# A change to a kernel

A Trainium2 kernel in raw Bass. Each change is traced through the code before it is run; then its result is given, and at the end why.

## The inputs

From the reference program:

~~~python
D_MODEL = 1024
BATCH = 1
SEQ = 1024
DEPTH = 1
RET_HEADS = 4
RET_DK = 128
RET_DV = 256
RET_CHUNK = 128
NSA_HEADS = 8
NSA_KV_GROUPS = 2
NSA_GROUP_HEADS = NSA_HEADS // NSA_KV_GROUPS
NSA_DK = 64
CMP_BLOCK = 32
CMP_STRIDE = 16
CMP_HIDDEN = 256
SEL_BLOCK = 64
SEL_TOPK = 8
WINDOW = 512
D_FF = 2816
CONV_W = 3
EPS = 1e-6
NEG = -1e30
FORCE = 1e9
IN_SIZES = (RET_HEADS * RET_DK, RET_HEADS * RET_DK, RET_HEADS * RET_DV, RET_HEADS * RET_DV,
            NSA_HEADS * NSA_DK,
            NSA_KV_GROUPS * NSA_DK, NSA_KV_GROUPS * NSA_DK, NSA_KV_GROUPS * NSA_DK,
            NSA_KV_GROUPS * NSA_DK, NSA_KV_GROUPS * NSA_DK, NSA_KV_GROUPS * NSA_DK,
            3 * NSA_HEADS, D_MODEL, D_MODEL)
N_IN = sum(IN_SIZES)
_first_inputs = first_inputs
_narrow_inputs = first_inputs
D_MIX = D_MODEL
D_RWKV = D_MIX // 2
D_S5 = D_MIX - D_RWKV
RWKV_HEAD = 64
N_RWKV_HEADS = D_RWKV // RWKV_HEAD
LORA_W = 64
LORA_A = 64
LORA_G = 128
S5_CH = 16
S5_STATE = 64
def setup_inputs(seed=0):
    out = dict(first_inputs(seed))
    for name, value in second_inputs(seed + 1).items():
        if name != "x":
            out[name + "_2"] = value
    return out
def setup_inputs(seed=0):
    import zlib
    import numpy as np
    out = dict(_drawn_inputs(seed))
    spreads = {}
    factors = {'cmp_b1_v': 3.581,
     'b_ada_2': 8.0,
     'rw_w2_2': 8.0,
     'rw_a0_2': 8.0,
     'rw_a2_2': 4.957,
     'rw_k_k_2': 23.07,
     'rw_k_a_2': 7.902,
     'rw_lnx_w_2': 32.166,
     'rw_lnx_b_2': 200.0,
     's5_a_re_2': 64.0,
     's5_a_im_2': 64.0,
     's5_log_dt_2': 64.0,
     's5_b_re_2': 64.0,
     's5_b_im_2': 64.0,
     's5_c_re_2': 64.0,
     's5_c_im_2': 64.0,
     's5_b_glu_2': 28.746,
     's5_gain_2': 24.631}
    for name, (base, spread) in spreads.items():
        noise = np.random.default_rng([zlib.crc32(name.encode()), seed]).standard_normal(out[name].shape)
        drawn = base * np.exp(spread * noise) if base else spread * noise
        out[name] = __import__('jax').numpy.asarray(drawn.astype(out[name].dtype))
    for name, factor in factors.items():
        out[name] = (out[name] * factor).astype(out[name].dtype)
    return out
~~~

## The kernel

This version passes the check below. Parts that the changes do not touch are left out, as marked.

~~~python
from contextlib import ExitStack, contextmanager
import numpy as np
import concourse.bass as bass
from concourse import mybir
P = 128
F32 = mybir.dt.float32
F32R = mybir.dt.float32r
ACT = mybir.ActivationFunctionType
ALU = mybir.AluOpType
AX = mybir.AxisListType.X
S = 1024
D = 1024
# ... lines 13 to 45 left out
    def at(self, name, kib, shape, dtype=F32):
# ... lines 47 to 64 left out
class Steps:
    def __init__(self, eng, sem, base=0):
        self.eng, self.sem, self.base, self.n = eng, sem, base, 0
    def do(self, ins):
        self.n += 1
        ins.then_inc(self.sem, 1)
        return ins
    def wait(self):
        self.eng.wait_ge(self.sem, self.base + self.n)
    def link(self, ins):
        self.do(ins)
        self.wait()
# ... lines 77 to 148 left out
    last = None
# ... lines 150 to 152 left out
        last = tile_products(nc, acc, w_hi, w_lo, hi, lo, k, k_tiles, w_cols)
# ... lines 154 to 180 left out
class FirstTiles:
# ... lines 182 to 189 left out
        self.rows = [mem.at(f"prm_rows{r}", 193 + 0.5 * r, [P, P]) for r in range(PRM_ROWS)]
# ... lines 191 to 228 left out
    def dve_part(self, dve, s, normed, rows_ps):
        nc, env, stats = self.nc, self.env, self.stats
        steps = Steps(dve, s["start_step"])
# ... lines 232 to 302 left out
def rms_programs(nc, mem, env, block, s, tot, name, at, tails, act_middle=None, ready_sums=None):
    xT, ones, ident = env["xT"], env["ones"], env["ident"]
    sq = [mem.at(f"{name}_sq{b}", at + 4 * b, [P, S]) for b in range(2)]
    sums = ready_sums or mem.at(f"{name}_sums", at + 8, [P, S])
    compact = mem.at(f"{name}_compact", at + 12, [P, NT])
    row = mem.at(f"{name}_row", at + 13, [NT, P])
# ... lines 309 to 327 left out
    def _(dve):
# ... lines 329 to 336 left out
        steps = Steps(dve, s["norm_step"])
# ... lines 338 to 361 left out
        self.sums = sums
    def programs(self, block, s, tot, at, act_middle=None):
# ... lines 364 to 404 left out
class TwoNorms(SplitNorm):
    LAST_LOW = KD - 1
    SEMS = "total root_done diag_done rstd_done norm_step hi_done lo_done first_low mid_done modulated "
    def programs(self, block, s, tot, other, at):
# ... lines 409 to 443 left out
        def _(dve):
            steps = Steps(dve, s["norm_step"])
# ... lines 446 to 462 left out
def norm_out(nc, mem, env, name, gain, out, sums):
# ... lines 464 to 466 left out
    rows = [mem.at(f"{name}_rows{i}", 128 + 4 * i, [P, D]) for i in range(NT)]
# ... lines 468 to 470 left out
    with phase(nc, mem, "gains_ready total norm_step root_done stored turned0 turned1 turned2 read0 read1 read2 ", banks) as (block, s, ps):
# ... lines 472 to 486 left out
        def _(dve):
            for k in range(KD):
                nc.vector.tensor_scalar(diag[k][:], ident[:], prm[:, gain + k:gain + k + 1], None, ALU.mult).then_inc(s["gains_ready"], 1)
            steps = Steps(dve, s["norm_step"])
# ... lines 491 to 519 left out
class Modulation:
    SEMS = "ada_in0 ada_in1 ada_step ada_part ada_summed ada_taken "
    def __init__(self, nc, mem, env, name, w_ada, first, count, raw_at, part_at):
        self.nc, self.prm, self.ones, self.w_ada, self.first, self.count = nc, env["prm"], env["ones"], w_ada, first, count
        self.raw = [mem.at(f"{name}_ada_raw{i}", a, [P, KD, ADA_W]) for i, a in enumerate(raw_at)]
        self.part = [mem.at(f"{name}_ada_part{i}", part_at + 2 * i, [P, ADA_W]) for i in range(2)]
# ... lines 526 to 530 left out
    def weigh(self, dve, s, i):
        nc, n = self.nc, len(self.raw)
        raw, part = self.raw[i % n], self.part[i % 2]
# ... lines 534 to 537 left out
        steps = Steps(dve, s["ada_step"], (KD - 1) * i)
        steps.link(nc.vector.tensor_scalar(part[:], raw[:, 0, :], factor(0), None, ALU.mult))
        for k in range(1, KD):
            last = nc.vector.scalar_tensor_tensor(out=part[:], in0=raw[:, k, :], scalar=factor(k), in1=part[:], op0=ALU.mult, op1=ALU.add)
# ... lines 542 to 544 left out
    def column_sums(self, pe, s, i, banks):
# ... lines 546 to 548 left out
        for j in range(ADA_W // P):
            last = self.nc.tensor.matmul(banks[:, i % 2, j:j + 1], self.part[i % 2][:, j * P:(j + 1) * P], self.ones[:, 0:1], start=True, stop=True)
# ... lines 551 to 692 left out
PAIR_SLOTS = 7
A11_B11, S1_T1, S2_T2, A12_B21, S3_T3, A22_T4, S4_B22 = range(PAIR_SLOTS)
# ... lines 695 to 710 left out
def feed_forward(nc, mem, env, name, up, down, kind, norm, sums, spill, xsave, gate=None):
# ... lines 712 to 718 left out
    a_hi = mem.at(f"{name}_ahi", 168, [P, PAIR_SLOTS, 4, P], F32R)
    a_lo = mem.at(f"{name}_alo", 182, [P, PAIR_SLOTS, 4, P], F32R)
    a_sum = mem.at(f"{name}_asum", 182, [P, PAIR_SLOTS, 4, P])
    s4 = mem.at(f"{name}_s4", 196, [P, 4, P])
# ... lines 723 to 729 left out
    d_row = [mem.at(f"{name}_drow{r}", a, [P, D]) for r, a in enumerate(row_at)]
    w_ring = [40 + 4 * i for i in range(W_RING)] + [8, 12]
    g_ring = [96 + 4 * i for i in range(G_RING)] + [16, 20]
    w_hi = [mem.at(f"{name}_whi{i}", a, [P, HALF], F32R) for i, a in enumerate(w_ring)]
    w_lo = [mem.at(f"{name}_wlo{i}", a + 2, [P, HALF], F32R) for i, a in enumerate(w_ring)]
    w_sum = [mem.at(f"{name}_wsum{i}", a + 2, [P, HALF]) for i, a in enumerate(w_ring)]
    g_hi = [mem.at(f"{name}_ghi{i}", a, [P, HALF], F32R) for i, a in enumerate(g_ring)]
    g_lo = [mem.at(f"{name}_glo{i}", a + 2, [P, HALF], F32R) for i, a in enumerate(g_ring)]
    g_raw = [mem.at(f"{name}_graw{i}", a + 2, [P, HALF]) for i, a in enumerate(g_ring)]
    g_t = mem.at(f"{name}_gt", 26, [P, 3, HALF])
    sq = [[mem.at(f"{name}_sq{i}{b}", 194 + 4 * i + 2 * b, [P, HALF]) for b in range(2)] for i in range(len(sums))]
    ring = lambda i: (i - 2) % W_RING if i >= 2 else W_RING + i
    turn = lambda i: (i - 2) // W_RING + 1 if i >= 2 else 1
    ROWS = half_rows()
    row_index = {rc: m for m, rc in enumerate(ROWS)}
    piece = lambda r, h: d_row[r][:, h * HALF:(h + 1) * HALF]
    tile_of = lambda p: p // 2 + HF * (p % 2)
    LAST = FT - 1
    names = ("raw_in0 raw_in1 x_saved total norm_step root_done diag_low diag_high rstd_done mid_done modulated b_high b_low_v b_low_p "
             "t1_made t2_made t3_made t4_made t_high t_low t3_low "
             "high0 high1 high3 high4 high5 high6 low0 low1 low3 low4 low5 low6 s12_made s3_made s4_made front_done first_done "
             "done0 done1 done2 done3 done4 done5 done6 s1_done u2_done u3_done c11_read c12_read c21_read c22_read "
             "vector_step conv_done activated g_made gt_step gt_made g_stored0 g_stored1 t_stored "
             "w_high w_low g_high g_low s_step s_made uses_done bank_done down_read x_back00 x_back01 x_back10 x_back11 "
             "square_done sum_done ")
    names += " ".join(f"row_in{i}" for i in range(ROW_SEMS)) + " " + " ".join(f"g_in{i}" for i in range(G_RING + 2)) + " "
    with phase(nc, mem, names, [(f"bk{i}", [P, NH, HALF], F32) for i in range(4)]) as (block, s, ps):
        bank = lambda i: ps[f"bk{i // 2}"][:, i % 2, :]
        tot = ps["bk3"]
        rstd = tot[:].rearrange("p h t -> p (h t)")
        a0, b0 = ps["bk0"], ps["bk1"]
        bank_a, bank_b, bank_c = (lambda p, i=i: bank(4 * (p % 2) + i) for i in range(3))
        spare = 3
        halves = lambda k: slice(A11_B11, A22_T4 + 1, 5) if k < 4 else slice(A12_B21, S4_B22 + 1, 3)
        quarter = [[h[:, 4 * r:4 * r + 4, t * HALF:(t + 1) * HALF] for t in range(2)] for r in range(2)]
        T1, T2, T3, T4 = quarter[0][0], quarter[1][1], quarter[0][1], quarter[1][0]
        def part(p, n, r):
            return raw[p % 2][n][:, 4 * r:4 * r + 4, :]
        @block.sync
        def _(sp):
            def load_pair(p):
                q = p % 2
                if p >= 2:
                    sp.wait_ge(s["low5"], p - 1)
                    sp.wait_ge(s["high5"], p - 1)
                    if p >= 3:
                        sp.wait_ge(s["s4_made"], p - 2)
# ... lines 777 to 781 left out
            def store_gated(p):
# ... lines 783 to 785 left out
                sp.wait_ge(s["gt_made"], e + 1)
# ... lines 787 to 789 left out
                sp.dma_start(spill[e, 4:7].rearrange("s p c -> p s c"), g_t[:]).then_inc(s["t_stored"], 16)
            def load_row(m):
                r, h = ROWS[m]
                if r == 0 and h == 0:
                    sp.wait_ge(s["low5"], LAST)
                    sp.wait_ge(s["high5"], LAST)
                    sp.wait_ge(s["s4_made"], LAST - 1)
                    sp.wait_ge(s["s3_made"], LAST - 1)
                elif r == 2 and h == 0:
                    sp.wait_ge(s["low5"], FT)
                    sp.wait_ge(s["high5"], FT)
                    sp.wait_ge(s["s4_made"], LAST)
# ... lines 802 to 808 left out
            def load_step(i):
# ... lines 810 to 819 left out
                sp.wait_ge(s["t_stored"], 16 * (e + 1))
# ... lines 821 to 838 left out
            for i in range(8, N_STEP):
                load_step(i)
                if i == 10:
                    sp.wait_ge(s["g_stored0"], 16 * HF)
                    sp.wait_ge(s["g_stored1"], 16 * HF)
                    sp.wait_ge(s["t_stored"], 16 * HF)
                if i in X_BACK:
                    k, t = X_BACK[i]
                    c = slice(t * HALF, (t + 1) * HALF)
                    sp.dma_start(xT[:, k:k + 4, c], xsave[:, k:k + 4, c]).then_inc(s[f"x_back{k // 4}{t}"], 16)
        @block.gpsimd
        def _(pool):
            def low(slot, source, count):
                pool.wait_ge(s[f"high{slot}"], count)
                nc.gpsimd.tensor_tensor(a_lo[:, slot], source, a_hi[:, slot], ALU.subtract).then_inc(s[f"low{slot}"], 1)
            low(A11_B11, part(0, 0, 0), 1)
            low(S4_B22, part(0, 1, 0), 1)
            low(A12_B21, part(0, 0, 1), 1)
            low(A22_T4, part(0, 1, 1), 1)
            for k in range(1, KD, 2):
                pool.wait_ge(s["b_high"], k + 1)
                nc.gpsimd.tensor_tensor(b_lo[:, halves(k), k % 4, :], h[:, k, :].rearrange("p (h t) -> p h t", h=NH),
                                        b_hi[:, halves(k), k % 4, :], ALU.subtract).then_inc(s["b_low_p"], 1)
            low(A11_B11, part(1, 0, 0), 2)
            low(A12_B21, part(1, 0, 1), 2)
            low(A22_T4, part(1, 1, 1), 2)
            low(A11_B11, part(2, 0, 0), 3)
            for p in range(2, FT):
                low(A12_B21, part(p, 0, 1), p + 1)
                if p < LAST:
                    low(A11_B11, part(p + 1, 0, 0), p + 2)
                low(A22_T4, part(p, 1, 1), p + 1)
        @block.tensor
        def _(pe):
            def norm_sums():
                for i in range(NT):
                    last = nc.tensor.matmul(tot[:, 0, i:i + 1], in_sums[:, i * P:(i + 1) * P], ones[:, 0:1], start=True, stop=True)
                last.then_inc(s["total"], 1)
                for half, made in enumerate(("diag_low", "diag_high")):
                    pe.wait_ge(s[made], 1 if half == 0 else NT // 2)
                    nc.tensor.matmul(tot[:, half, :], ones[:], diag[:, half * NT // 2:(half + 1) * NT // 2, :],
                                     start=True, stop=True).then_inc(s["rstd_done"], 1)
            def passes(out, w, x_slots, k, first, last, reopened=False):
                for i, (wt, xt) in enumerate(((a_hi, b_hi), (a_hi, b_lo), (a_lo, b_hi))):
                    for o, x in zip(out, x_slots):
                        ins = nc.tensor.matmul(o, wt[:, w, k, :], xt[:, x, k, :], start=first and i == 0, stop=last and i == 2,
                                               skip_group_check=reopened)
                return ins
# ... lines 887 to 905 left out
            def p1(p):
                pe.wait_ge(s["low0"], p + 1)
                if p == 2:
                    pe.wait_ge(s["conv_done" if kind == "conv" else "activated"], 1)
# ... lines 910 to 912 left out
            def p5(p):
                pe.wait_ge(s["low1"], p)
                if p == 1:
                    pe.wait_ge(s["t_low"], 1)
                if p == 2:
                    pe.wait_ge(s["g_made"], 1)
                if p >= 3:
                    pe.wait_ge(s["c12_read"], p - 2)
                product(S1_T1, bank_c(p), True)
            def p6(p):
# ... lines 923 to 925 left out
                product(S2_T2, bank_a(p), False)
# ... lines 927 to 947 left out
            def down_product(i, n):
# ... lines 949 to 955 left out
                out = bank(4 * BANK_SET[q] + n)
# ... lines 957 to 997 left out
        def _(act):
            def high(slot, source, count):
                nc.scalar.activation(a_hi[:, slot], source, ACT.Copy).then_inc(s[f"high{slot}"], 1)
            def first_high():
                act.wait_ge(s["raw_in0"], 32)
                high(A11_B11, part(0, 0, 0), 1)
                high(S4_B22, part(0, 1, 0), 1)
                high(A12_B21, part(0, 0, 1), 1)
                high(A22_T4, part(0, 1, 1), 1)
            def high_11(p):
# ... lines 1008 to 1012 left out
                high(A11_B11, part(p, 0, 0), p + 1)
            def high_sums(p):
                act.wait_ge(s["s12_made"], p)
                nc.scalar.activation(a_hi[:, S1_T1:S2_T2 + 1], a_sum[:, S1_T1:S2_T2 + 1], ACT.Copy).then_inc(s["high1"], 1)
            def high_12(p):
# ... lines 1018 to 1021 left out
                high(A12_B21, part(p, 0, 1), p + 1)
            def high_22(p):
# ... lines 1024 to 1027 left out
                high(A22_T4, part(p, 1, 1), p + 1)
            def high_s3(p):
                act.wait_ge(s["s3_made"], p)
                high(S3_T3, a_sum[:, S3_T3], p)
            def high_s4(p):
                act.wait_ge(s["s4_made"], p)
# ... lines 1034 to 1037 left out
                high(S4_B22, s4[:], p + 1)
# ... lines 1039 to 1056 left out
            def activate(p):
                out = g_out[p % 2]
                if p >= 2:
                    act.wait_ge(s[f"g_stored{p % 2}"], 16 * (p // 2))
                    act.wait_ge(s["gt_made"], p // 2)
                if kind == "conv":
                    act.wait_ge(s["conv_done"], p + 1)
                    nc.scalar.activation(out[:], out[:], ACT.Gelu_apprx_tanh).then_inc(s["activated"], 1)
                elif p == 0:
                    act.wait_ge(s["first_done"], 1)
                    nc.scalar.activation(out[:].rearrange("p (h t) -> p h t", h=NH), a0[:], ACT.Silu).then_inc(s["activated"], 1)
                else:
                    act.wait_ge(s["c12_read"], p)
                    nc.scalar.activation(out[:], a_out[:], ACT.Silu).then_inc(s["activated"], 1)
# ... lines 1071 to 1088 left out
            def squares(q, n):
                k, half = TARGET[q][0] + n, TARGET[q][1]
                m = 4 * sum(COMPLETES[0:q]) + n
                act.wait_ge(s["down_read"], 4 * q + n + 1)
                if m >= 2:
                    act.wait_ge(s["sum_done"], len(sums) * (m - 1))
                for i, (g, _) in enumerate(sums):
                    by = {} if g is None else dict(scale=prm[:, g + k:g + k + 1])
                    nc.scalar.activation(sq[i][n % 2][:], xT[:, k, half * HALF:(half + 1) * HALF], ACT.Square, **by).then_inc(s["square_done"], 1)
            act.wait_ge(s["norm_step"], 2)
            nc.scalar.activation(compact[:], compact[:], ACT.Sqrt).then_inc(s["root_done"], 1)
            act.wait_ge(s["root_done"], 1)
            for i in range(NT // 2, NT):
                nc.scalar.activation(diag[:, i, :], ident[:], ACT.Copy, scale=compact[:, i:i + 1]).then_inc(s["diag_high"], 1)
            first_high()
            for k in range(KD):
                act.wait_ge(s["mid_done"], k + 1)
                if scale is not None:
                    nc.scalar.activation(h[:, k, :], h[:, k, :], ACT.Identity, bias=prm[:, shift + k:shift + k + 1],
                                         scale=prm[:, scale + k:scale + k + 1]).then_inc(s["modulated"], 1)
                    act.wait_ge(s["modulated"], k + 1)
                nc.scalar.activation(b_hi[:, halves(k), k % 4, :], h[:, k, :].rearrange("p (h t) -> p h t", h=NH), ACT.Copy).then_inc(s["b_high"], 1)
            high_11(1)
            high_t(S1_T1, T1, "t1_made")
            high_12(1)
            high_sums(1)
            high_t(S2_T2, T2, "t2_made")
            copy_s1(1)
            high_t(S3_T3, T3, "t3_made")
            high_s3(1)
            high_11(2)
            high_22(1)
            copy_u2(1)
            high_s4(1)
            activate(0)
            high_t(A22_T4, T4, "t4_made")
            high_12(2)
            copy_u3(1)
            high_sums(2)
            for p in range(1, FT):
                if p >= 2:
                    high_s4(p)
                    activate(p - 1)
                    copy_u2(p)
                    if p < LAST:
                        high_sums(p + 1)
                        high_12(p + 1)
                    else:
                        high_step(0)
# ... lines 1138 to 1157 left out
        def _(dve):
            steps = Steps(dve, s["vector_step"])
            down_steps = Steps(dve, s["s_step"])
            tt = nc.vector.tensor_tensor
            def norm_and_low():
                dve.wait_ge(s["total"], 1)
                norm_steps = Steps(dve, s["norm_step"])
                norm_steps.link(nc.vector.tensor_scalar(compact[:], tot[:, 0, 0:NT], 1.0 / D, EPS, ALU.mult, ALU.add))
                norm_steps.do(nc.vector.reciprocal(compact[:], compact[:]))
                dve.wait_ge(s["root_done"], 1)
                tt(diag[:, 0:NT // 2, :], ident[:].rearrange("p (o c) -> p o c", o=1).broadcast_to([P, NT // 2, P]),
                   compact[:, 0:NT // 2].rearrange("p (i o) -> p i o", o=1).broadcast_to([P, NT // 2, P]), ALU.mult).then_inc(s["diag_low"], 1)
                dve.wait_ge(s["rstd_done"], 2)
                for k in range(KD):
                    if k == KD - 1:
                        dve.wait_ge(s["x_saved"], 16)
                    if gain is None:
                        tt(h[:, k, :], xT[:, k, :], rstd, ALU.mult).then_inc(s["mid_done"], 1)
                    else:
                        nc.vector.scalar_tensor_tensor(out=h[:, k, :], in0=xT[:, k, :], scalar=prm[:, gain + k:gain + k + 1], in1=rstd,
                                                       op0=ALU.mult, op1=ALU.mult).then_inc(s["mid_done"], 1)
                    if k % 2:
                        low_b(k - 1)
            def low_b(k):
                dve.wait_ge(s["b_high"], k + 1)
                tt(b_lo[:, halves(k), k % 4, :], h[:, k, :].rearrange("p (h t) -> p h t", h=NH), b_hi[:, halves(k), k % 4, :],
                   ALU.subtract).then_inc(s["b_low_v"], 1)
            def low_t(slot, t, count):
                dve.wait_ge(s["t_high"], count)
                tt(b_lo[:, slot], t, b_hi[:, slot], ALU.subtract).then_inc(s["t_low"], 1)
            def make_t1_t3_t2():
                dve.wait_ge(s["b_low_p"], 4)
                dve.wait_ge(s["b_low_v"], 4)
                tt(T1, quarter[0][1], quarter[0][0], ALU.subtract).then_inc(s["t1_made"], 1)
                tt(T3, quarter[1][1], quarter[0][1], ALU.subtract).then_inc(s["t3_made"], 1)
                dve.wait_ge(s["t1_made"], 1)
                tt(T2, quarter[1][1], T1, ALU.subtract).then_inc(s["t2_made"], 1)
            def make_t4():
                dve.wait_ge(s["first_done"], 1)
                dve.wait_ge(s["t2_made"], 1)
                tt(T4, quarter[1][0], T2, ALU.subtract).then_inc(s["t4_made"], 1)
            def make_s1_s2_s4(p):
                dve.wait_ge(s[f"raw_in{p % 2}"], 32 * (p // 2 + 1))
                if p >= 2:
                    dve.wait_ge(s["done2"], p - 1)
                    dve.wait_ge(s["low6"], p)
                steps.link(tt(a_sum[:, S1_T1], part(p, 1, 0), part(p, 1, 1), ALU.add))
                tt(a_sum[:, S2_T2], a_sum[:, S1_T1], part(p, 0, 0), ALU.subtract).then_inc(s["s12_made"], 1)
                dve.wait_ge(s["s12_made"], p)
                tt(s4[:], part(p, 0, 1), a_sum[:, S2_T2], ALU.subtract).then_inc(s["s4_made"], 1)
            def low_s1_s2(p):
                dve.wait_ge(s["high1"], p)
                dve.wait_ge(s["s4_made"], p)
                tt(a_lo[:, S1_T1:S2_T2 + 1], a_sum[:, S1_T1:S2_T2 + 1], a_hi[:, S1_T1:S2_T2 + 1], ALU.subtract).then_inc(s["low1"], 1)
            def make_s3(p):
                if p >= 2:
                    dve.wait_ge(s["done4"], p - 1)
                tt(a_sum[:, S3_T3], part(p, 0, 0), part(p, 1, 0), ALU.subtract).then_inc(s["s3_made"], 1)
            def low_s3(p):
                dve.wait_ge(s["high4"], p)
                tt(a_lo[:, S3_T3], a_sum[:, S3_T3], a_hi[:, S3_T3], ALU.subtract).then_inc(s["low4"], 1)
            def low_s4(p):
                dve.wait_ge(s["high6"], p + 1)
                tt(a_lo[:, S4_B22], s4[:], a_hi[:, S4_B22], ALU.subtract).then_inc(s["low6"], 1)
            def read_c11(p):
# ... lines 1223 to 1226 left out
                if p >= 2:
                    dve.wait_ge(s["conv_done"] if kind == "conv" else s["activated"], p)
                tt(a_out[:, 0:HALF], s1[:], bank_b(p), ALU.add).then_inc(s["c11_read"], 1)
            def read_c22(p):
                dve.wait_ge(s["done1"], p)
                dve.wait_ge(s["u3_done"], p)
                if p >= 2:
                    dve.wait_ge(s["g_made"], p)
# ... lines 1235 to 1239 left out
            def convolve(p):
# ... lines 1241 to 1254 left out
                if p >= 2:
                    dve.wait_ge(s["gt_made"], p // 2)
# ... lines 1257 to 1261 left out
                last.then_inc(s["conv_done"], 1)
            def gate_out(p):
                out = g_out[p % 2]
                dve.wait_ge(s["activated"], p + 1)
                if p == 0:
                    dve.wait_ge(s["first_done"], 1)
                    o = out[:].rearrange("p (h t) -> p h t", h=NH)
                    tt(o, o, b0[:], ALU.mult).then_inc(s["g_made"], 1)
                else:
# ... lines 1271 to 1273 left out
                    tt(out[:, HALF:S], out[:, HALF:S], c22[:], ALU.mult).then_inc(s["g_made"], 1)
            def gated_sums(p):
                e = p // 2
                gt = Steps(dve, s["gt_step"], 3 * e)
                dve.wait_ge(s["g_made"], p + 1)
# ... lines 1279 to 1282 left out
                else:
                    dve.wait_ge(s["t_stored"], 16 * e)
# ... lines 1285 to 1289 left out
                tt(g_t[:, 2, :], b21, g_t[:, 1, :], ALU.subtract).then_inc(s["gt_made"], 1)
# ... lines 1291 to 1323 left out
            def add_down(q, n):
# ... lines 1325 to 1327 left out
                    dve.wait_ge(s["uses_done"], HF * (q + 1))
                k, half = TARGET[q][0] + n, TARGET[q][1]
                dve.wait_ge(s[f"x_back{k // 4}{half}"], 16)
                if q > 0:
                    dve.wait_ge(s["down_read"], 4 * q)
                x, out = xT[:, k, half * HALF:(half + 1) * HALF], bank(4 * BANK_SET[q] + n)
                if gate is None:
                    tt(x, x, out, ALU.add).then_inc(s["down_read"], 1)
                else:
                    nc.vector.scalar_tensor_tensor(out=x, in0=out, scalar=prm[:, gate + k:gate + k + 1], in1=x,
                                                   op0=ALU.mult, op1=ALU.add).then_inc(s["down_read"], 1)
            def add_squares(q, n):
                half, fresh = TARGET[q][1], q in (P2_, P7_)
                m = 4 * sum(COMPLETES[0:q]) + n
                for i in range(len(sums)):
                    total = sums[i][1][:, half * HALF:(half + 1) * HALF]
                    dve.wait_ge(s["square_done"], len(sums) * m + i + 1)
                    if fresh and n == 0:
                        nc.vector.tensor_copy(total, sq[i][0][:]).then_inc(s["sum_done"], 1)
                    else:
                        dve.wait_ge(s["sum_done"], len(sums) * (m - 1) + i + 1)
                        tt(total, total, sq[i][n % 2][:], ALU.add).then_inc(s["sum_done"], 1)
            norm_and_low()
            make_t1_t3_t2()
            make_s1_s2_s4(1)
            low_t(S1_T1, T1, 1)
            low_s1_s2(1)
            low_t(S2_T2, T2, 2)
            dve.wait_ge(s["t_high"], 3)
            tt(b_lo[:, S3_T3], T3, b_hi[:, S3_T3], ALU.subtract).then_inc(s["t3_low"], 1)
            make_s3(1)
            low_s3(1)
            convolve(0)
            make_t4()
            low_t(A22_T4, T4, 4)
            gate_out(0)
            low_s4(1)
            for p in range(1, FT):
                if p >= 2:
                    read_c12(p - 1)
                    convolve(p - 1)
                    low_s4(p)
                    gate_out(p - 1)
                    if p % 2 == 0:
                        gated_sums(p - 1)
                if p < LAST:
                    make_s1_s2_s4(p + 1)
                    low_s1_s2(p + 1)
                read_c11(p)
# ... lines 1377 to 1413 left out
def projections_and_retention(nc, mem, env, w_in, projT, Y, s5d, N_, selT, ocmp, then, ins):
# ... lines 1415 to 1421 left out
    at = 104
# ... lines 1423 to 1430 left out
    on = [mem.at(f"ret_on{q}", 183 + q, [P, RET_DV]) for q in range(2)]
# ... lines 1432 to 1441 left out
    rows = mem.at("s5_rows", 172, [GP, 3, P])
# ... lines 1443 to 1476 left out
    before = mem.at("cmp_before", 196, [P, N_BLK, N_BLK])
# ... lines 1478 to 1487 left out
    names += ("consts chunk_loaded0 chunk_loaded1 chunk_loaded2 chunk_loaded3 gates_loaded silu_done turned kv_copied scores_masked "
              "q_scaled out_done state_done stats_done deviation_done normed y_gated vector_step scalar_step "
# ... lines 1490 to 1496 left out
    with phase(nc, mem, names, banks, keep=("unit_stored0", "unit_stored1")) as (block, s, ps):
# ... lines 1498 to 2010 left out
        def _(dve):
            steps = Steps(dve, s["vector_step"])
# ... lines 2013 to 2202 left out
            def s5_turns(known):
                top = lambda ri: turns[:, ri, :, known:known + 1].broadcast_to([P, GP, n])
                n = min(known, NCK - 1 - known)
                part = lambda ri, at: turns[:, ri, :, at:at + n]
# ... lines 2207 to 2209 left out
                last = complex_product(part(0, known + 1), part(1, known + 1), part(0, 1), part(1, 1), top(0), top(1), t0, t1)
# ... lines 2211 to 2387 left out
class SplitTilesAndKeys(SplitTiles):
# ... lines 2389 to 2393 left out
        self.one = mem.one
# ... lines 2395 to 2398 left out
        rows = NSA_D + N_KROWS
# ... lines 2400 to 2421 left out
    def pool_part(self, pool):
# ... lines 2423 to 2425 left out
        steps = Steps(pool, s["query_step"])
        split_queries(self.nc, steps, self.one, N["qh"], N["q_high"][0][0], N["q_low"][0][0]).then_inc(s["query_split"], 1)
        load_queries(self.nc, pool, N["q_raw"][0][1], self.projT, self.selT, self.ins, 1, s["second_in"])
    def second_queries(self, pool):
# ... lines 2430 to 2432 left out
        steps = Steps(pool, s["second_step"])
# ... lines 2434 to 2453 left out
def nsa_attend(nc, mem, env, N, projT, selT, ocmp, then, ins):
# ... lines 2455 to 2462 left out
    names += "o_in0 o_in1 o_in2 o_in3 o_in4 o_in5 o_in6 o_in7 vector_step pool_step weight_loaded weight_high weight_split"
# ... lines 2464 to 2467 left out
    tiles = lambda i, r: i + 1 - first(i, r)
    GROUPS, before = [], []
# ... lines 2470 to 2475 left out
    left = [f"{n}_stored{b}" for n in ("unit", "ya") for b in range(2)]
    with phase(nc, mem, names, banks, drop=left) as (block, s, ps):
# ... lines 2478 to 2495 left out
        def _(pool):
            steps = Steps(pool, s["pool_step"])
# ... lines 2498 to 2598 left out
        def _(dve):
# ... lines 2600 to 2604 left out
            steps = Steps(dve, s["vector_step"])
# ... lines 2606 to 2660 left out
L = 64
# ... lines 2662 to 2666 left out
def rwkv_buffers(mem):
    return dict(
# ... lines 2669 to 2672 left out
        masks=mem.at("rw_masks", 194, [P, 10, L]),
        eye2=mem.at("rw_eye2", 201, [P, L]),
# ... lines 2675 to 2678 left out
def load_rwkv_constants(sp, rw, ins, sem):
# ... lines 2680 to 2682 left out
    for name in ("masks", "eye2", "pick", "blockmeans", "blockones"):
        sp.dma_start(rw[name][:], ins[f"k_{name}"]).then_inc(sem, 16)
def rwkv_bank_uses():
    at, count = {}, {b: 0 for b in RWKV_BANKS}
# ... lines 2687 to 2759 left out
def rwkv(nc, mem, env, zT, rw, ins, then, channel):
    prm, ident, hi, lo, xT = env["prm"], env["ident"], env["hi"], env["lo"], env["xT"]
    T, NL = RWKV_TILES, RWKV_LEVELS
    at = rwkv_bank_uses()
    GT, H, ST, eyew = (mem.at(f"rw_{n}", 4 * i, [P, 16, L]) for i, n in enumerate(("GT", "H", "ST", "eyew")))
# ... lines 2765 to 2768 left out
    M = [mem.at(f"rw_M{g}", 56 + 4 * g, [P, 2, 4, 2, L]) for g in range(4)]
# ... lines 2770 to 2776 left out
    X0 = [mem.at(f"rw_X{g}", 172 + 2 * g, [P, 2, 2, 2, L]) for g in range(4)]
    QT0 = [mem.at(f"rw_QT{g}", 180 + g, [P, 4, L]) for g in range(4)]
    QQ = [mem.at(f"rw_QQ{b}", 184 + 2 * b, [P, 2, 4, L]) for b in range(2)]
    Pm = [mem.at(f"rw_P{b}", 188 + b, [P, 4, L]) for b in range(2)]
    XA = [mem.at(f"rw_XA{b}", 190 + 2 * b, [P, 4, P]) for b in range(2)]
    gate_w, gate_b = (mem.at(f"rw_gate_{n}", 128 + 4 * i, [P, S]) for i, n in enumerate("wb"))
    blockmeans, blockones, glo, lora, wa2, g2, eye2, pick, masks = (rw[n] for n in "blockmeans blockones glo lora wa2 g2 eye2 pick masks".split())
# ... lines 2784 to 2788 left out
    rows = [slice(0, L), slice(L, P)]
    halves = [slice(t * HALF, (t + 1) * HALF) for t in range(NH)]
    raw, w_hi, w_lo = (x[0] for x in mem.weights)
    names = "weight_loaded weight_high weight_split channel_in " + " ".join(f"written_{b} read_{b}" for b in RWKV_BANKS) + (
        " const_in z_in consts_done keys_raw keys_squared cs_done excl_done e1_done e2_done"
        " excl_exp mix_done bonus_rhs keys_inv keys_root keys_used keys_done r_done bb_done kb_done ab_done qt_done eyew_done"
        " st_done y_squared y_inv y_root y_affine y_bonus y_last gate_weighed high low vector_step pool_step")
    banks = [(n, [P, 2, HALF], F32) for n in "XWPQ"]
    left = ("unit_stored1", "rs_stored")
# ... lines 2798 to 2800 left out
    with phase(nc, mem, names, banks, drop=left) as (block, s, ps):
        X, W, PB, QB = (ps[n] for n in "XWPQ")
# ... lines 2803 to 2833 left out
        def _(pe):
# ... lines 2835 to 2870 left out
                    pe.wait_ge(s["z_in"], 48 * f + 48)
                    pe.wait_ge(s["keys_done"], f + 1)
                    pe.wait_ge(s["bb_done"], f + 1)
                    pe.wait_ge(s["kb_done"], f + 1)
                for j in range(2):
                    free(pe, f"X{j}", "nat", f, g)
                    c = slice((2 * g + j) * P, (2 * g + j + 1) * P)
                    for i, x in enumerate((kk, bb, kb, v)):
                        last = nc.tensor.transpose(X[:, j, i * P:(i + 1) * P], x[:, c], ident[:])
                    last.then_inc(s[f"written_X{j}"], 1)
            def pair_products(f, g):
                if g == 0:
                    pe.wait_ge(s["ab_done"], f + 1)
                    pe.wait_ge(s["r_done"], f + 1)
                n, bank = ("Q", QB) if g % 2 else ("P", PB)
                for h in range(2):
                    free(pe, f"{n}{h}", "m", f, g)
                r = R[f % 2]
                for m, (left, right) in enumerate(((a, kk), (k, kk), (a, r), (k, r))):
                    for j in range(2):
                        for q in range(2):
                            c = 4 * g + 2 * j + q
                            t = slice(c * L, (c + 1) * L)
                            for h in range(2):
                                last = nc.tensor.matmul(bank[rows[q], h, (2 * m + j) * L:(2 * m + j + 1) * L], left[rows[h], t], right[rows[h], t],
                                                        start=True, stop=True)
                                if (m, j, q) == (3, 1, 1):
                                    last.then_inc(s[f"written_{n}{h}"], 1)
            def masked_values(f, g):
                b = g % 2
                taken(pe, "X0", "nat", f, g)
                taken(pe, "X1", "nat", f, g)
                for h in range(2):
                    taken(pe, f"{'Q' if b else 'P'}{h}", "m", f, g)
                free(pe, f"X{b}", "mv", f, g)
                for h in range(2):
                    for j in range(2):
                        x = 2 * h + j
                        for q in range(2):
                            last = nc.tensor.matmul(X[rows[q], b, x * L:(x + 1) * L], M[g][rows[q], h, 1, j, :], nat[g][rows[q], j, 2, rows[h]],
                                                    start=True, stop=True)
                last.then_inc(s[f"written_X{b}"], 1)
            def inverse_start(f, g):
                b, n2 = g % 2, g // 2
                pe.wait_ge(s["qt_done"], 4 * f + g + 1)
                free(pe, f"Q{b}", "start", f, n2)
                for x in range(4):
                    for q in range(2):
                        nc.tensor.matmul(QB[rows[q], b, x * L:(x + 1) * L], QT0[g][rows[q], x, :], eye2[rows[q], :],
                                         start=(x == 0), stop=False, skip_group_check=True)
                for x in range(4):
                    for q in range(2):
                        last = nc.tensor.matmul(QB[rows[q], b, (4 + x) * L:(5 + x) * L], eye2[rows[q], :], QT0[g][rows[q], x, :],
                                                start=False, stop=False, skip_group_check=True)
                last.then_inc(s[f"written_Q{b}"], 1)
            def p_products(f, n2, i, b):
                g = 2 * n2 + b
                if i == 0:
                    taken(pe, f"Q{b}", "start", f, n2)
                else:
                    taken(pe, f"Q{b}", "qq", f, n2, i - 1)
                free(pe, f"P{b}", "p", f, n2, i)
                for h in range(2):
                    for j in range(2):
                        x = 2 * h + j
                        for q in range(2):
                            last = nc.tensor.matmul(PB[rows[q], b, x * L:(x + 1) * L], M[g][rows[q], h, 0, j, :], QQ[b][rows[q], 0, x, :],
                                                    start=True, stop=True)
                last.then_inc(s[f"written_P{b}"], 1)
            def q_products(f, n2, i, b):
                taken(pe, f"P{b}", "p", f, n2, i)
                for x in range(4):
                    for q in range(2):
                        if i < NL - 1:
                            nc.tensor.matmul(QB[rows[q], b, x * L:(x + 1) * L], QQ[b][rows[q], 1, x, :], Pm[b][rows[q], x, :],
                                             start=False, stop=False, skip_group_check=True)
                for x in range(4):
                    for q in range(2):
                        last = nc.tensor.matmul(QB[rows[q], b, (4 + x) * L:(5 + x) * L], Pm[b][rows[q], x, :], QQ[b][rows[q], 1, x, :],
                                                start=False, stop=(i == NL - 1), skip_group_check=True)
                last.then_inc(s[f"written_Q{b}"], 1)
            def solved(f, g):
                b, n2 = g % 2, g // 2
                taken(pe, f"Q{b}", "qq", f, n2, NL - 1)
                taken(pe, f"X{b}", "mv", f, g)
                free(pe, f"P{b}", "xa", f, n2)
                for h in range(2):
                    for j in range(2):
                        x = 2 * h + j
                        for q in range(2):
                            last = nc.tensor.matmul(PB[rows[q], b, x * P:(x + 1) * P], QQ[b][rows[q], 1, x, :],
                                                    X0[g][rows[q], h, j].rearrange("p e d -> p (e d)"), start=True, stop=True)
                last.then_inc(s[f"written_P{b}"], 1)
            def readout(f, n2):
                for b in range(2):
                    taken(pe, f"P{b}", "xa", f, n2)
                    free(pe, f"X{b}", "rn", f, n2)
                for gs in range(2):
                    g = 2 * n2 + gs
                    for j in range(2):
                        for h in range(2):
                            x = 2 * h + j
                            for kind in range(2):
                                c = slice(((2 * kind + gs) * 2 + j) * L, ((2 * kind + gs) * 2 + j + 1) * L)
                                for q in range(2):
                                    last = nc.tensor.matmul(X[rows[h], q, c], XA[gs][rows[q], x, rows[kind]], M[g][rows[q], h, 2, j, :],
                                                            start=True, stop=(kind == 0), skip_group_check=True)
                                    if kind == 1:
                                        last = nc.tensor.matmul(X[rows[h], q, c], nat[g][rows[q], j, 2, rows[h]], M[g][rows[q], h, 3, j, :],
# ... lines 2980 to 2982 left out
            def transitions(f, n2):
                n, bank = ("Q", QB) if n2 else ("X", X)
                for q in range(2):
                    free(pe, f"{n}{q}", "gh", f, n2)
                for gs in range(2):
                    g = 2 * n2 + gs
                    for j in range(2):
                        c = [slice(((2 * kind + gs) * 2 + j) * L, ((2 * kind + gs) * 2 + j + 1) * L) for kind in range(2)]
                        for h in range(2):
                            x = 2 * h + j
                            for q in range(2):
                                nc.tensor.matmul(bank[rows[h], q, c[0]], XA[gs][rows[q], x, 0:L], nat[g][rows[q], j, 0, rows[h]],
                                                 start=True, stop=True, skip_group_check=True)
                            for q in range(2):
                                nc.tensor.matmul(bank[rows[h], q, c[1]], nat[g][rows[q], j, 0, rows[h]], XA[gs][rows[q], x, L:P],
                                                 start=True, stop=False, skip_group_check=True)
                                last = nc.tensor.matmul(bank[rows[h], q, c[1]], nat[g][rows[q], j, 1, rows[h]], nat[g][rows[q], j, 2, rows[h]],
# ... lines 3000 to 3002 left out
            def scan(f, c):
# ... lines 3004 to 3008 left out
                for h in range(2):
                    last = nc.tensor.matmul(X[rows[h], 0, 0:L], GT[rows[h], c, :], ST[rows[h], c, :], start=True, stop=True)
                last.then_inc(s["written_X0"], 1)
            def outputs(f, t):
                taken(pe, "X0", "scan", f, 8 * t + 6)
                free(pe, f"W{t}", "y", f)
                for i in range(8):
                    c = 8 * t + i
                    for h in range(2):
                        last = nc.tensor.matmul(W[rows[h], t, i * L:(i + 1) * L], ST[rows[h], c, :], rh[rows[h], c * L:(c + 1) * L], start=True, stop=True)
# ... lines 3019 to 3034 left out
            def last_gate(f, t):
                free(pe, f"P{t}", "last_gate", f)
                nc.tensor.matmul(PB[:, t, :], g2[:, f * P:(f + 1) * P], glo[:, halves[t]], start=True, stop=True).then_inc(s[f"written_P{t}"], 1)
# ... lines 3038 to 3134 left out
        def _(act):
# ... lines 3136 to 3173 left out
            def masked_values(f, g):
                b = g % 2
                written(act, f"X{b}", "mv", f, g)
                nc.scalar.activation(X0[g][:, :, :, 1, :], X[:, b, 0:4 * L].rearrange("p (h j d) -> p h j d", h=2, j=2), ACT.Copy).then_inc(s[f"read_X{b}"], 1)
            def inverse_start(f, g):
                b = g % 2
                written(act, f"Q{b}", "start", f, g // 2)
                nc.scalar.activation(QQ[b][:].rearrange("p e x c -> p (e x c)"), QB[:, b, :], ACT.Copy).then_inc(s[f"read_Q{b}"], 1)
            def inverse_step(f, n2, i, b):
                written(act, f"Q{b}", "qq", f, n2, i)
                if i < NL - 1:
                    nc.scalar.activation(QQ[b][:].rearrange("p e x c -> p (e x c)"), QB[:, b, :], ACT.Copy).then_inc(s[f"read_Q{b}"], 1)
                else:
                    nc.scalar.activation(QQ[b][:, 1].rearrange("p x c -> p (x c)"), QB[:, b, 4 * L:8 * L], ACT.Copy).then_inc(s[f"read_Q{b}"], 1)
            def solved(f, n2):
                for b in range(2):
                    written(act, f"P{b}", "xa", f, n2)
                    nc.scalar.activation(XA[b][:].rearrange("p x c -> p (x c)"), PB[:, b, :], ACT.Copy).then_inc(s[f"read_P{b}"], 1)
# ... lines 3192 to 3202 left out
            def weighed_gate(f, t):
                written(act, f"P{t}", "last_gate", f)
                nc.scalar.activation(gate_w[:, halves[t]], PB[:, t, :], ACT.Copy, scale=col("rw_lnx_w_2", f)).then_inc(s["gate_weighed"], 1)
# ... lines 3206 to 3275 left out
        def _(pool):
            steps = Steps(pool, s["pool_step"])
            ends = lambda: e1[:].rearrange("p (c t) -> p c t", t=L)[:, :, L - 1:L].broadcast_to([P, 16, L])
            chunks = lambda x: x[:].rearrange("p (c t) -> p c t", t=L)
            def inverse_start(f, g):
# ... lines 3281 to 3283 left out
                wide = [P, 2, 2, L]
                q = QT0[g][:].rearrange("p (h j) c -> p h j c", h=2)
                steps.link(nc.gpsimd.tensor_tensor(q, M[g][:, :, 0], masks[:, 4, :].unsqueeze(1).unsqueeze(1).broadcast_to(wide), ALU.mult))
                nc.gpsimd.tensor_tensor(q, q, eye2[:].unsqueeze(1).unsqueeze(1).broadcast_to(wide), ALU.add).then_inc(s["qt_done"], 1)
            def chunk_decays(f):
# ... lines 3289 to 3291 left out
                nc.gpsimd.tensor_tensor(eyew[:], eye2[:].unsqueeze(1).broadcast_to([P, 16, L]), ends(), ALU.mult).then_inc(s["eyew_done"], 1)
# ... lines 3293 to 3335 left out
        def _(dve):
            st = Steps(dve, s["vector_step"])
# ... lines 3338 to 3373 left out
            def pair_masks(f, g):
                n, bank = ("Q", QB) if g % 2 else ("P", PB)
                for h in range(2):
                    written(dve, f"{n}{h}", "m", f, g)
                    tt(M[g][:, h], bank[:, h, :].rearrange("p (m j c) -> p m j c", m=4, j=2),
                       masks[:, 0:4, :].unsqueeze(2).broadcast_to([P, 4, 2, L]), ALU.mult).then_inc(s[f"read_{n}{h}"], 1)
            def inverse_step(f, n2, i, b):
                written(dve, f"P{b}", "p", f, n2, i)
                tt(Pm[b][:], PB[:, b, 0:4 * L].rearrange("p (x c) -> p x c", c=L), masks[:, 5 + i, :].unsqueeze(1).broadcast_to([P, 4, L]), ALU.mult)\
                    .then_inc(s[f"read_P{b}"], 1)
            def kind_of(bank, kind):
                return bank[:, :, kind * 4 * L:(kind + 1) * 4 * L].rearrange("p q (c t) -> p c q t", t=L)
            def readout(f, n2):
                c = slice(n2 * HALF, (n2 + 1) * HALF)
                fold = lambda x: x.rearrange("p (c q t) -> p c q t", q=2, t=L)
# ... lines 3389 to 3396 left out
            def transitions(f, n2):
                n, bank = ("Q", QB) if n2 else ("X", X)
# ... lines 3399 to 3402 left out
                st.do(tt(fold(GT), kind_of(bank, 0), fold(eyew), ALU.add))
                for q in range(2):
                    nc.vector.tensor_copy(fold(H)[:, :, q, :], kind_of(bank, 1)[:, :, q, :]).then_inc(s[f"read_{n}{q}"], 1)
# ... lines 3406 to 3408 left out
            def state(f, c):
# ... lines 3410 to 3415 left out
                tt(ST[:, c + 1, :], X[:, 0, 0:L], H[:, c, :], ALU.add).then_inc(s["read_X0"], 1)
# ... lines 3417 to 3434 left out
            def gated_bonus(f, t):
                dve.wait_ge(s["gate_weighed"], t + 1)
                st.do(nc.vector.scalar_tensor_tensor(out=gate_b[:, halves[t]], in0=bonus[f % 3][:, halves[t]], scalar=col("rw_lnx_b_2", f),
                                                     in1=PB[:, t, :], op0=ALU.add, op1=ALU.mult))
# ... lines 3439 to 3617 left out
def projections2_and_s5(nc, mem, env, w_in2, proj2T, uperm, yperm, xsave, gated, gate_rs, s5d, sums, rw, mod, ins):
# ... lines 3619 to 3636 left out
    row = mem.at("glu_row", 28.5, [NT, P])
# ... lines 3638 to 3653 left out
    W = mem.at("s5_W", 184, [P, 2, GP, NCK])
# ... lines 3655 to 3660 left out
    names += ("x_done rest_done x_saved turns_in vin_in decay_in u_in wc_in z_done v_read scanned states_done toep_zero banded y_done "
              "y_copied y_stored0 y_stored1 y_stored2 y_stored3 vector_step y_in0 y_in1 y_in2 y_in3 gelu_done z_high z_split gate_summed "
              "gate_total gate_inverse gate_root gate_turned gate_row gate_spread rs_copied rs_stored opened0 opened1 rw_consts ") + mod.SEMS
    banks = [("acc0", [P, NH, HALF], F32), ("acc1", [P, NH, HALF], F32), ("tot", [P, NH, HALF], F32), ("zy", [P, NH, HALF], F32)]
    with phase(nc, mem, names, banks, keep=("unit_stored1", "rs_stored")) as (block, s, ps):
# ... lines 3666 to 3890 left out
        def _(dve):
            steps = Steps(dve, s["vector_step"])
# ... lines 3893 to 4050 left out
def rwkv_constants():
# ... lines 4052 to 4054 left out
    i, t = (np.arange(P) % L)[:, None], np.arange(L)[None, :]
# ... lines 4056 to 4059 left out
    head = np.arange(P) // L
    same = head[:, None] == head[None, :]
    own = (head[:, None] == np.arange(2)[None, :]).astype(f)
    c["k_pick"] = np.concatenate([own, own / f(L)], 1)
    row, tile = np.arange(16)[:, None, None], np.arange(NT)[None, :, None]
    c["k_sel"] = (row == 2 * tile + head[None, None, :]).astype(f)
    c["k_blockmeans"] = same.astype(f) / f(L)
# ... lines 4067 to 4079 left out
    mem.one = env["ones"][:, 0:1]
# ... lines 4081 to 4109 left out
    sums, sums_g = (mem.at(f"square_sums{i}", (36, 202.5)[i], [P, S]) for i in range(2))
# ... lines 4111 to 4113 left out
    rows = lambda w: (lambda f: w.rearrange("a (f p) n -> f (a p) n", p=P)[f])
# ... lines 4115 to 4141 left out
~~~

## The check

Each version is built for the chip and then run in the instruction-level simulator with its race detector on. The run must end, and the outputs must be finite and agree with the reference within bounds. A version can fail by a data race, a semaphore race, a deadlock, NaN or inf, wrong values, a read of memory that it has not written, or a refusal by the build. The simulator fills memory that was never written with NaN and refuses most reads of bytes that still belong to an earlier tile.

## Change 1, to the kernel above

~~~diff
--- before.py
+++ after.py
@@ -2891,8 +2891,9 @@
                         for q in range(2):
                             c = 4 * g + 2 * j + q
                             t = slice(c * L, (c + 1) * L)
+                            out = rows[1 - q] if m == 0 else rows[q]
                             for h in range(2):
-                                last = nc.tensor.matmul(bank[rows[q], h, (2 * m + j) * L:(2 * m + j + 1) * L], left[rows[h], t], right[rows[h], t],
+                                last = nc.tensor.matmul(bank[out, h, (2 * m + j) * L:(2 * m + j + 1) * L], left[rows[h], t], right[rows[h], t],
                                                         start=True, stop=True)
                                 if (m, j, q) == (3, 1, 1):
                                     last.then_inc(s[f"written_{n}{h}"], 1)
@@ -2916,11 +2917,10 @@
                 free(pe, f"Q{b}", "start", f, n2)
                 for x in range(4):
                     for q in range(2):
-                        nc.tensor.matmul(QB[rows[q], b, x * L:(x + 1) * L], QT0[g][rows[q], x, :], eye2[rows[q], :],
+                        r = rows[1 - q]
+                        nc.tensor.matmul(QB[r, b, x * L:(x + 1) * L], QT0[g][r, x, :], eye2[r, :],
                                          start=(x == 0), stop=False, skip_group_check=True)
-                for x in range(4):
-                    for q in range(2):
-                        last = nc.tensor.matmul(QB[rows[q], b, (4 + x) * L:(5 + x) * L], eye2[rows[q], :], QT0[g][rows[q], x, :],
+                        last = nc.tensor.matmul(QB[rows[q], b, (4 + x) * L:(5 + x) * L], eye2[r, :], QT0[g][r, x, :],
                                                 start=False, stop=False, skip_group_check=True)
                 last.then_inc(s[f"written_Q{b}"], 1)
             def p_products(f, n2, i, b):
@@ -2934,7 +2934,8 @@
                     for j in range(2):
                         x = 2 * h + j
                         for q in range(2):
-                            last = nc.tensor.matmul(PB[rows[q], b, x * L:(x + 1) * L], M[g][rows[q], h, 0, j, :], QQ[b][rows[q], 0, x, :],
+                            r = rows[1 - q]
+                            last = nc.tensor.matmul(PB[rows[q], b, x * L:(x + 1) * L], M[g][r, h, 0, j, :], QQ[b][r, 0, x, :],
                                                     start=True, stop=True)
                 last.then_inc(s[f"written_P{b}"], 1)
             def q_products(f, n2, i, b):
@@ -2942,10 +2943,8 @@
                 for x in range(4):
                     for q in range(2):
                         if i < NL - 1:
-                            nc.tensor.matmul(QB[rows[q], b, x * L:(x + 1) * L], QQ[b][rows[q], 1, x, :], Pm[b][rows[q], x, :],
+                            nc.tensor.matmul(QB[rows[1 - q], b, x * L:(x + 1) * L], QQ[b][rows[q], 1, x, :], Pm[b][rows[q], x, :],
                                              start=False, stop=False, skip_group_check=True)
-                for x in range(4):
-                    for q in range(2):
                         last = nc.tensor.matmul(QB[rows[q], b, (4 + x) * L:(5 + x) * L], Pm[b][rows[q], x, :], QQ[b][rows[q], 1, x, :],
                                                 start=False, stop=(i == NL - 1), skip_group_check=True)
                 last.then_inc(s[f"written_Q{b}"], 1)
~~~

### Trace

1. The diff, in order.
   - `pair_products`: for `m == 0` the output half becomes `rows[1 - q]`. Touches PB/QB columns `j*64:(j+1)*64`, and so `M[g][:, h, 0, j]`.
   - `inverse_start`: Q goes from `QT0[g][r]` into `QB[r, b, x]`, and QT from the same operands into `QB[rows[q], b, 4+x]`. The two x loops become one.
   - `p_products`: reads `M[g][r, h, 0, j]` and `QQ[b][r, 0, x]`, writes `PB[rows[q]]`.
   - `q_products`: Q output moves to `QB[rows[1 - q], b, x]`. The two x loops become one.
   - No semaphore, buffer, shape or space changes.

2. `pair_products`. Does some block stay unwritten, or does the increment move? For m=0, j=0, g=0: q=0 writes chunk 0 to partitions 64-127 and q=1 writes chunk 1 to 0-63, columns 0-63 of bank h. Both halves are still written once. The increment sits on (m, j, q) = (3, 1, 1) for each h, still the last matmul into its bank. Matmuls start and complete in program order by the Trainium skill's TensorE page, so that increment still covers the m=0 blocks. Row tile h writes only bank h, as before.

3. Do the elementwise readers of the m=0 block depend on the half? `pair_masks` multiplies by `masks[:, 0:4, :]`, and GpSimd forms QT0 from `M[g][:, :, 0]`, `masks[:, 4]` and `eye2`. The masks are built from `i = (np.arange(P) % L)`, which repeats for partitions 0-63 and 64-127. The line filling each mask is left out, but nothing printed distinguishes the halves. QT0 therefore holds chunk q at `rows[1-q]`, with the same values as before.

4. Layout after `inverse_start`. With q=0, r = 64-127. Q of chunk 0 lands at 64-127 (swapped); QT of chunk 0 lands at 0-63 (unswapped). ScalarE copies the whole bank to QQ, keeping partitions. So `QQ[b][.., 0]` is swapped and `QQ[b][.., 1]` is not.

5. `p_products`, q=0: `M[g][64:128, h, 0, j]` is chunk 0 and `QQ[b][64:128, 0, x]` is chunk 0. The output at 0-63 is chunk 0, unswapped. The contraction halves of both operands agree. The DVE copy to Pm with `masks[:, 5 + i, :]` keeps it there.

6. `q_products`, q=0: `QQ[b][0:64, 1, x]` and `Pm[b][0:64, x]` are both chunk 0. The Q update goes to 64-127, where chunk 0's Q lives; the QT update goes to 0-63, where chunk 0's QT lives. `solved` reads `QQ[b][rows[q], 1]` against `X0[g][rows[q]]`, and `masked_values` and `readout` read m=1, 2, 3, all unswapped. The algebra of the relocation holds.

7. Accumulation bits in `inverse_start`. Is every quadrant of the bank cleared before its first `start=False` write? The flags are `start=(x == 0)` on the Q matmul and `start=False` on the QT matmul. By the Trainium skill's PSUM page, a first matmul clears the bits over the whole 2 KiB bank in the quadrants it writes, leaving data alone; a later matmul adds where the bit is set and overwrites where it is clear. First trips, bank b:
   - x=0, q=0, Q: output 64-127, columns 0-63, `start=True`. Clears bits of 64-127.
   - x=0, q=0, QT: output 0-63, columns 256-319, `start=False`. Partitions 0-63 are not yet cleared by this group. The block is written and its bits are set.
   - x=0, q=1, Q: output 0-63, columns 0-63, `start=True`. Clears all bits of 0-63 in this bank, including columns 256-319 just written. The data there stays.
   - x=0, q=1, QT: output 64-127, columns 256-319. Bits clear, overwritten and set.
   - x=1 to x=3: all `start=False`, into columns with clear bits; overwritten and set. The last, x=3, fills columns 192-255 and 448-511 correctly.

   Before the change both x=0 starts came ahead of every QT matmul, since QT had its own loop.

8. Was the early QT write itself right? For g=0, bank Q0 was last written by odd-g `pair_products`, every matmul with `start=True`; the last per quadrant is columns 448-511, so its clear leaves columns 256-319 clear and the early write overwrites. Other uses may leave other bits; that is not needed for the finding.

9. What does the cleared bit do? At i=0, `q_products` x=0, q=0 writes `QB[0:64, b, 256:320]` with `start=False`. The bit is clear, so P^T·QT replaces QT instead of being added to it. The copied `QQ[b][0:64, 1, 0]` loses the starting term, which contains the identity from `q + eye2`. The bit is then set, so i=1 up to NL-1 accumulate onto the wrong base. `solved` uses that block for h=0, j=0, q=0: one chunk in each group g (chunk 4g), in every f. The error enters XA, then `readout` and `transitions`, and through GT and H the later states. No NaN from never-written memory enters, because every byte read was written, and the values likely stay finite. `skip_group_check=True` leaves no group check here.

10. Row tiles. Before, in `inverse_start` and `q_products`, quadrants 0-63 of bank b took only row tile 0. Now `inverse_start` writes 0-63 from row tile 64 (QT, q=0) and immediately from row tile 0 (Q, q=1). `q_products` likewise mixes q=1's Q and q=0's QT on 0-63. The PSUM page says two TensorE writes from different row tiles of one tiling mode into one bank and quadrant collide. No wait separates these neighbours. This is a second real fault, a bank conflict, if the detector models overlap between two matmuls of one engine.

11. Weighing. The relocation is consistent, and cross-engine waits are intact. The cleared bits of step 7 damage the inverse on every schedule, since PE writes land in issue order. The conflict of step 10 depends on concurrency between row tiles and could be reported earlier. The forecast is a failure, most likely by finite wrong values, with a PSUM bank conflict as the runner-up.

Verdict before the run: it gives wrong values (chance of passing: 3 in 100).

### Result

The version failed with a data race.

~~~text
PsumBankConflict: PSUM bank conflict (core 0): PE WRITE(Q_23140) and the earlier PE WRITE(Q_23140) both use PSUM bank 6, partitions 0-31, and nothing orders them: the earlier instruction is PE instruction #10018 and engine PE is only synchronized with PE instructions through #9997. PSUM collision: two Tensor Engine matmuls from different row tiles (stationary operands at SBUF partitions 64 and 0, tiling mode 64x64) write the same PSUM bank quadrant (partitions 0-63 and 0-63) without ordering. The PE array runs different row tiles of one tiling mode concurrently; on trn2 this is NRT error 1004 (PSUM_COLLISION) at 4 or more fp32 columns per matmul and silently wrong sums at 1-2 columns.
Prior Instruction I-23432 :  PE Matmult out=[dt.float32@Q_23140_set+256:[[1024, 64], [1, 64]]] in=[dt.float32@rw_QT0_23065_set+16384:[[256, 64], [1, 64]], dt.float32@rw_eye2_20851_set+4096:[[64, 64], [1, 64]]] start_tensor_calc=False stop_tensor_calc=False tile_size=(64, 64) tile_position=(64, 0) 
Current Instruction I-23433 :  PE Matmult out=[dt.float32@Q_23140_set:[[1024, 64], [1, 64]]] in=[dt.float32@rw_eye2_20851_set:[[64, 64], [1, 64]], dt.float32@rw_QT0_23065_set:[[256, 64], [1, 64]]] start_tensor_calc=True stop_tensor_calc=False tile_size=(64, 64) tile_position=(0, 0) 
~~~

## Trying a fix

Steps 10 and 7 found both faults. I-23432 is the x=0, q=0 QT write from row tile 64; I-23433 is the q=1 Q write from row tile 0. Repair: in `inverse_start` and `q_products`, all Q writes, then a PE completion wait, then QT.

~~~diff
--- before.py
+++ after.py
@@ -2793,5 +2793,5 @@
         " const_in z_in consts_done keys_raw keys_squared cs_done excl_done e1_done e2_done"
         " excl_exp mix_done bonus_rhs keys_inv keys_root keys_used keys_done r_done bb_done kb_done ab_done qt_done eyew_done"
-        " st_done y_squared y_inv y_root y_affine y_bonus y_last gate_weighed high low vector_step pool_step")
+        " st_done y_squared y_inv y_root y_affine y_bonus y_last gate_weighed high low vector_step pool_step q_ordered")
     banks = [(n, [P, 2, HALF], F32) for n in "XWPQ"]
     left = ("unit_stored1", "rs_stored")
@@ -2912,4 +2912,5 @@
                                                     start=True, stop=True)
                 last.then_inc(s[f"written_X{b}"], 1)
+            q_order = Steps(pe, s["q_ordered"])
             def inverse_start(f, g):
                 b, n2 = g % 2, g // 2
@@ -2919,6 +2920,10 @@
                     for q in range(2):
                         r = rows[1 - q]
-                        nc.tensor.matmul(QB[r, b, x * L:(x + 1) * L], QT0[g][r, x, :], eye2[r, :],
-                                         start=(x == 0), stop=False, skip_group_check=True)
+                        last = nc.tensor.matmul(QB[r, b, x * L:(x + 1) * L], QT0[g][r, x, :], eye2[r, :],
+                                                start=(x == 0), stop=False, skip_group_check=True)
+                q_order.link(last)
+                for x in range(4):
+                    for q in range(2):
+                        r = rows[1 - q]
                         last = nc.tensor.matmul(QB[rows[q], b, (4 + x) * L:(5 + x) * L], eye2[r, :], QT0[g][r, x, :],
                                                 start=False, stop=False, skip_group_check=True)
@@ -2944,6 +2949,10 @@
                     for q in range(2):
                         if i < NL - 1:
-                            nc.tensor.matmul(QB[rows[1 - q], b, x * L:(x + 1) * L], QQ[b][rows[q], 1, x, :], Pm[b][rows[q], x, :],
-                                             start=False, stop=False, skip_group_check=True)
+                            last = nc.tensor.matmul(QB[rows[1 - q], b, x * L:(x + 1) * L], QQ[b][rows[q], 1, x, :], Pm[b][rows[q], x, :],
+                                                    start=False, stop=False, skip_group_check=True)
+                if i < NL - 1:
+                    q_order.link(last)
+                for x in range(4):
+                    for q in range(2):
                         last = nc.tensor.matmul(QB[rows[q], b, (4 + x) * L:(5 + x) * L], Pm[b][rows[q], x, :], QQ[b][rows[q], 1, x, :],
                                                 start=False, stop=(i == NL - 1), skip_group_check=True)
~~~

Within each loop a quadrant now receives one row tile, and the wait on the last Q matmul orders the two loops. Both `start=True` clears precede every QT write, so the identity term survives. `Steps` counts its own increments, and the last `q_products` pass, without Q matmuls, adds none. The risks are one more semaphore and the left-out mask line, which must treat both halves alike; both look small. Chance of passing: 88 in 100.

The patched version passed the check.

The pass confirms that the waits order the Q and QT loops to the detector's satisfaction and that the half swap gives right values; the patched version was not run on a chip. It cures the fault: the swap stays, and each wait stands where the row tile of a quadrant changes. It gives up the merged x loops and any overlap between Q and QT matmuls. The loop split and the waits were not tested apart.

## Why change 1 failed

The Trainium skill's PSUM page decides: different row tiles may not write one bank and quadrant at the same time, disjoint columns included, and software has to order them.

Before the change, `inverse_start` and `q_products` took operands and output at the same `rows[q]`, so in them each half of bank b had one row tile. Separate x loops alone do not restore that (not run): the last Q at q = 1 in `inverse_start` comes from row tile 0 and the first QT from row tile 64, both into 0-63.

A chip would be harmed: the page measures error 1004 at 4 or more fp32 columns per matmul, and these have 64.

The trace in hindsight. Step 10 found the exact pair, but step 11 ranked it below wrong values. Step 10 left it conditional, "if the detector models overlap between two matmuls of one engine", although the check lists races as failures and the PSUM page names this case. The conflict arises at the second and third matmuls of the changed loop, long before outputs are compared; that order alone placed it first.

Step 11 also called step 7 certain "on every schedule". With the row tiles colliding, what the bank holds is not settled by issue order alone.

Step 7's arithmetic otherwise stands under the page's zero-region rule. The damage in step 9 was never run by itself, since the race ended the run first. The patched version removes both faults at once: the Q loop, with its x = 0 starts, precedes the first QT matmul. Steps 5 and 6 hold, as the pass with the swapped halves bears out.

To carry over. When a change moves a matmul's operands or output to another partition half, list for each PSUM bank and quadrant the row tile of every writer between waits. Two row tiles of one tiling mode there with no ordering are a bank conflict, even at disjoint columns, and it is met before any value is compared. Where two loops bring different row tiles of one tiling mode to one bank and quadrant, splitting them is enough only with a completion wait or an explicit drain between them.
